# A change to a kernel

A Trainium2 kernel in raw Bass. Each change is traced through the code before it is run; then its result is given, and at the end why.

## The inputs

From the reference program:

~~~python
D_MODEL = 1024
BATCH = 1
SEQ = 256
DEPTH = 2
CHUNK = 64
N_A_LAYERS = DEPTH // 2
N_B_LAYERS = DEPTH - N_A_LAYERS
MIX_WIDTH = D_MODEL
MEM_TOKENS = 256
MEM_HEADS = 4
MEM_WIDTH = D_MODEL // 4
MEM_HEAD_DIM = MEM_WIDTH // MEM_HEADS
A_WIDTH = MIX_WIDTH - MEM_WIDTH
A_HEADS = 4
A_HEAD_DIM = A_WIDTH // A_HEADS
A_CONV = 4
B_HEAD_DIM = 64
B_HEADS = A_WIDTH // B_HEAD_DIM
B_WIDTH = B_HEADS * B_HEAD_DIM
BAND_CHUNKS = 9
BAND = BAND_CHUNKS * CHUNK
KV_PAD = BAND - CHUNK
MAX_REL = 128
REL_SIZE = MAX_REL + CHUNK
D_FF = ((8 * D_MODEL // 3 + 127) // 128) * 128
FFN_CONV = 3
A_IN = 4 * A_WIDTH + 2 * A_HEADS + MEM_WIDTH
B_IN = B_WIDTH + MEM_WIDTH
EPS = 1e-6
GRID_W = 64
CTX_LEN = 256
NA_HEADS = 8
NA_HEAD_DIM = 64
NA_WIDTH = NA_HEADS * NA_HEAD_DIM
NA_KH = 8
NA_KW = 16
HG_HEADS = 4
HG_KEY_DIM = 128
HG_VAL_DIM = 128
HG_KEY = HG_HEADS * HG_KEY_DIM
HG_VAL = HG_HEADS * HG_VAL_DIM
HG_CHUNK = 32
D_FF_2 = 2816
CONV_W = 3
N_EVEN = (DEPTH + 1) // 2
N_ODD = DEPTH // 2
def setup_inputs(seed=0):
    out = dict(first_inputs(seed))
    for name, value in second_inputs(seed + 1).items():
        if name != "x":
            out[name + "_2"] = value
    return out
def setup_inputs(seed=0):
    import zlib
    import numpy as np
    out = dict(_drawn_inputs(seed))
    spreads = {}
    factors = {'a_conv_b': 6.293,
     'ffn_conv_b': 3.687,
     'norm_mix_w_2': 4.556,
     'norm_ffn_w_2': 5.873,
     'na_rpb_2': 8.0,
     'hg_lb_logits_2': 8.0,
     'hg_norm_w_2': 8.0,
     'od_conv_b_2': 64.0,
     'ffn_conv_b_2': 8.0,
     'final_norm_w_2': 8.228}
    for name, (base, spread) in spreads.items():
        noise = np.random.default_rng([zlib.crc32(name.encode()), seed]).standard_normal(out[name].shape)
        drawn = base * np.exp(spread * noise) if base else spread * noise
        out[name] = __import__('jax').numpy.asarray(drawn.astype(out[name].dtype))
    for name, factor in factors.items():
        out[name] = (out[name] * factor).astype(out[name].dtype)
    return out
~~~

## The kernel

This version passes the check below. Parts that the changes do not touch are left out, as marked.

~~~python
import concourse.bass as bass
from concourse import mybir
from contextlib import ExitStack
FP = mybir.dt.float32
FR = mybir.dt.float32r
U32 = mybir.dt.uint32
ACT = mybir.ActivationFunctionType
ALU = mybir.AluOpType
AXX = mybir.AxisListType.X
P = 128
D = 1024
KB = D // P
T = 256
# ... lines 14 to 63 left out
    jobs, unit, number, banked, last, ada, seen, split = {}, 0, 0, 0, [], {}, 0, [0]
# ... lines 65 to 77 left out
        jobs[name] = out
# ... lines 79 to 83 left out
B_BEGUN = {n: (6, 7, 0, 1, 2, 3, 4) for n in range(2)}
# ... lines 85 to 125 left out
def build(nc, io, out):
    JN = JOBS
    with ExitStack() as ctx:
# ... lines 129 to 146 left out
        ones = sb("ones", [P, P])
# ... lines 148 to 150 left out
        var = sb("var", [P, T])
# ... lines 152 to 180 left out
        sq = area(arena_floats - KB * T, KB, T)
# ... lines 182 to 213 left out
        rs2 = area(12544, T)
# ... lines 215 to 237 left out
        def vc(name, c=0, n=1):
            at = VECS[name][0] + c
            return vec[:, at:at + n]
# ... lines 241 to 248 left out
        Dn = [psum(f"D{i}") for i in range(4)]
        M0 = psum("M0")
        N0 = psum("N0")
# ... lines 252 to 280 left out
        FB = {0: [L[0], L[1], Dn[2], Dn[3]], 1: [N0, Dn[1], L[0], L[1]], 2: [L[0], L[1], N0, L[0]]}
        def ffn_bank(i, r):
            return FB[i if isinstance(i, int) and i < 2 else 2][r]
        NARROW = ([Dn[0], Dn[1]], [Dn[2][:, 0:T], Dn[2][:, T:512]], [N0[:, 0:T], Dn[3][:, 0:T]])
        WIDE = ([Dn[0], Dn[1], L[0], L[1]], [Dn[2][:], Dn[3][:]], [N0[:, 0:T], m_rows])
        ld = {n: sem(f"ld_{n}") for n in ("x", "vec", "con", "gate", "ctx", "band", "nbias", "hcons")}
        raw_full = [sem(f"raw_full{i}") for i in range(RING)]
        ld_mem = [sem(f"ld_mem{i}") for i in range(4)]
        ld_first = [sem(f"ld_first{i}") for i in range(3)]
        raw_used = [sem(f"raw_used{i}") for i in range(RING)]
        unit_hi = sem("unit_hi")
        job_done, job_evac = sem("job_done"), sem("job_evac")
# ... lines 293 to 299 stand in the diff
            "ml_post", "ml_rv", "ml_rs", "ml_h", "mix_hi_done", "mix_lo_done", "ffn_half", "ffn_low", "ffn_free", "ffn_y", "ffn_h", "ffn_act", "hdh_done", "hdl_done", "down_done",
            "at_sc", "at_max", "at_exp", "at_nrm", "at_tp", "at_pt", "at_o", "hgf_sig", "hgq_silu",
            "lb_in", "lb_exp", "hg_fg", "hg_g", "hg_b", "hg_bd", "hg_e", "hg_kd", "hg_vb", "hg_att", "hg_kdt",
            "hg_am", "hg_u", "hg_st", "hg_o", "hg_sq", "hg_ss", "hg_rv", "hg_rs", "hg_h", "od_h")}
        MIX = {"memA": 2, "ml": 4, "memB": 6, "B": 12, "hg": 16, "na": 20, "od": 24}
# ... lines 305 to 319 left out
        def _(sp):
# ... lines 321 to 327 left out
            sp.dma_start(gw[:], io["gate"]).then_inc(ld["gate"], 16)
# ... lines 329 to 338 left out
            for k in range(KB):
                sp.wait_ge(R["t_done"], KB * N_FINAL + k + 1)
# ... lines 341 to 343 left out
        def _(gp):
            nc.gpsimd.memset(ones[:], 1.0).then_inc(R["ones_set"], 1)
            nc.gpsimd.memset(sc[:], 0.0).then_inc(R["sc_clear"], 1)
# ... lines 347 to 354 left out
            gp.wait_ge(R["rs_done"], 4)
# ... lines 356 to 360 left out
            gp.wait_ge(R["mix_lo_done"], MIX["hg"])
            gp.dma_start(nbias, io["nax"]).then_inc(ld["nbias"], 16)
        @block.scalar
        def _(act):
            A = nc.scalar
            made, stats, applied, copied = [0], [0], [0], [0]
# ... lines 367 to 371 left out
            def rows_out():
                name, j = MODS[copied[0]]
                if copied[0] % 4 == 3:
                    act.wait_ge(*used(j.unit))
                    if copied[0] > 3:
                        act.wait_ge(R["ada_turned"], copied[0] // 4)
                    A.activation(ada_row[:], m_rows, ACT.Copy).then_inc(R["ada_out"], 1)
# ... lines 379 to 384 left out
            def jobs(name, after=None):
                for n, j in enumerate(JOBS[name]):
                    upto(ahead(j.unit))
                    if after:
                        if LAST[j.unit] == j.number + 1:
                            upto(ahead(j.unit) + 1)
                        act.wait_ge(job_evac, j.banked + 1)
                        after(n, j)
            def square(src, i):
                A.activation(sq[:, 2 * i:2 * i + 2, :], src[:, 2 * i:2 * i + 2, :], ACT.Square) \
                    .then_inc(R["sq_done"], 1)
            def root(dst=rs[:]):
                stats[0] += 1
                act.wait_ge(R["rv_done"], stats[0])
                A.activation(dst, var[:], ACT.Sqrt).then_inc(R["rs_done"], 1)
            def stat(src, ready):
                for i in range(4):
                    act.wait_ge(*ready(i))
                    square(src, i)
                root()
            def apply(shift=None, col=0, before=None):
# ... lines 406 to 409 left out
                for k in range(KB):
                    act.wait_ge(R["t_done"], base + k + 1)
# ... lines 412 to 479 left out
            def ffn(name, f, func):
# ... lines 481 to 495 left out
                def gate(i):
# ... lines 497 to 545 left out
            for i in range(4):
                b2, c = slice(2 * i, 2 * i + 2), slice(512 * i, 512 * i + 512)
                act.wait_ge(ld_mem[i], 16)
                A.activation(h_hi[:, b2, T:512], t[:, b2, :], ACT.Copy).then_inc(R["ctx_hi"], 1)
# ... lines 550 to 553 left out
                A.activation(whi[0][:, c], raw[0][:, c], ACT.Copy).then_inc(R["piece_hi"] if i < 3 else unit_hi, 1)
# ... lines 555 to 569 left out
            def first_silu():
                act.wait_ge(ld["vec"], 16)
                act.wait_ge(R["sc_clear"], 1)
                A.activation(sc[:, :, 6:8], vc("cc", 0, 16).rearrange("p (k n) -> p k n", n=2), ACT.Silu) \
                    .then_inc(R["cc_ready"], 1)
# ... lines 575 to 623 left out
                A.activation(mix_hi[:, 3 * i:3 * i + 3, :], m_hm[:, 3 * i:3 * i + 3, :], ACT.Copy) \
                    .then_inc(R["mix_hi_done"], 1)
            upto(JOBS["a_out"][0].unit)
            act.wait_ge(ld["ctx"], 16)
# ... lines 628 to 635 stand in the diff
            upto(JOBS["ffn0"][2].unit)
            root()
            ffn("ffn0", 0, ACT.Silu)
            for i in range(4):
                act.wait_ge(R["x_ready"], i + 1)
                square(x, i)
                rows_hi(lambda k: vc("kv_g", k), i)
            for i in range(4):
                rows_hi(lambda k: vc("mix_g", KB + k), i, T)
            upto(JOBS["kv_v0"][0].unit)
            root()
            jobs("kv_k0")
# ... lines 648 to 650 left out
            def ctx_hi(k):
# ... lines 652 to 655 left out
            attention(T_B, len(T_A), 2, NARROW, BESIDE_B, extra={23 + k: (lambda k=k: ctx_hi(k)) for k in range(KB)})
            upto(JOBS["b_out"][2].unit)
            def b_rows(n, j):
                square(x, n)
                rows_hi(lambda k: vc("ffn_g", KB + k), n)
                upto(JOBS["b_out"][3].unit)
            jobs("b_out", b_rows)
            upto(JOBS["ffn1"][2].unit)
            root()
            ffn("ffn1", 1, ACT.Silu)
            for i in range(4):
                act.wait_ge(R["x_ready"], 4 + i + 1)
                square(x, i)
                for c in (2 * i, 2 * i + 1):
                    A.activation(sg[:, c, :], x[:, c, :], ACT.Square, scale=vc("fin_g", c)).then_inc(R["sg_done"], 1)
            root()
# ... lines 672 to 676 left out
            A.activation(rs2, v1, ACT.Sqrt, scale=EPS).then_inc(R["rs1_done"], 1)
# ... lines 678 to 686 left out
            for e in range(2 * HGH + 2):
# ... lines 688 to 730 left out
                if e >= 2 and e % 2 == 0:
                    h = e // 2 - 1
                    act.wait_ge(R["hg_o"], e)
                    A.activation(hf[1][:, h, 0:T], N0[:, 0:T], ACT.Copy).then_inc(R["hg_sq"], 1)
                    A.activation(hf[0][:, h, 0:T], N0[:, 0:T], ACT.Square).then_inc(R["hg_sq"], 1)
                if 1 < e <= 2 * HGH:
                    rows_out()
                if e >= 3 and e % 2 == 1:
                    h = (e - 3) // 2
                    act.wait_ge(R["hg_rv"], h + 1)
                    A.activation(rs[:], var[:], ACT.Sqrt).then_inc(R["hg_rs"], 1)
# ... lines 742 to 749 left out
            root()
            act.wait_ge(R["mod_ready"], 2)
            apply(lambda k: mod[:, 0, 24 + k, 0:1])
            ffn("ffn2", 2, ACT.Gelu)
# ... lines 754 to 758 left out
            root()
# ... lines 760 to 774 left out
            root()
            apply(lambda k: mod[:, 1, 24 + k, 0:1])
            ffn("ffn3", 3, ACT.Gelu)
            stat(x, ffn_parts(3))
# ... lines 779 to 785 stand in the diff
            def sync():
                dve.wait_ge(dve_step, steps[0])
            def lo(v):
                dve.wait_ge(unit_hi, SPLIT[v] + 1)
# ... lines 790 to 792 left out
            def upto(v):
                while made[0] <= min(v, NU - 1):
                    if made[0] not in ADA_UNITS:
                        lo(made[0])
                    made[0] += 1
            def bank(j):
                return L[j.banked % 2]
            def jobs(name, evac, after={}):
                for n, j in enumerate(JOBS[name]):
                    upto(ahead(j.unit))
                    dve.wait_ge(job_done, j.number + 1)
                    evac(n, j, bank(j)).then_inc(job_evac, 1)
                    if n in after:
# ... lines 806 to 811 stand in the diff
                step(V.tensor_scalar(var[:], N0[:, 0:T], 1.0 / dim, EPS, ALU.mult, ALU.add))
                sync()
                V.reciprocal(var[:], var[:]).then_inc(R["rv_done"], 1)
            def apply(g, src=None, dst=None, shift=None, col=0, before=None, to_h=True):
                src = x if src is None else src
                dst = t if dst is None else dst
                dve.wait_ge(R["rs_done"], stats[0])
                if before:
                    dve.wait_ge(job_done, before)
                for k in range(KB + 1):
                    if k < KB:
                        V.scalar_tensor_tensor(dst[:, k, :], src[:, k, :], g(k), rs[:], ALU.mult, ALU.mult) \
                            .then_inc(R["t_done"], 1)
                    if to_h and k:
                        q = k - 1
                        dve.wait_ge(R["h_hi_done"], rounded[0] + q + 1)
                        a, b = h_lo[:, q, col // T, :], h_hi[:, q, col:col + T].bitcast(FP)
                        if shift is None:
# ... lines 830 to 833 left out
                applied[0] += 1
                if to_h:
                    rounded[0] += KB
            def rows_lo(g, i, col=0):
                for c in (2 * i, 2 * i + 1):
                    dve.wait_ge(R["h_hi_done"], rounded[0] + c + 1)
                    V.scalar_tensor_tensor(h_lo[:, c, col // T, :], x[:, c, :], g(c), h_hi[:, c, col:col + T].bitcast(FP),
                                           ALU.mult, ALU.subtract).then_inc(R["h_lo_done"], 1)
                if i == 3:
                    rounded[0] += KB
# ... lines 844 to 858 left out
            def attention(tl, t0, g0, mixbase, banks, beside={}, evac=None, after={}):
# ... lines 860 to 862 left out
                for s in range(pairs + 2):
                    fillers = [(i, *beside.get(i, (None, None))) for i in (2 * s, 2 * s + 1)]
                    if s < pairs:
                        for i in (2 * s, 2 * s + 1):
# ... lines 867 to 869 left out
                            if a["bias"] is None:
# ... lines 871 to 897 left out
                    for i, kind, j in fillers:
                        if kind == 1:
                            dve.wait_ge(job_done, j.number + 1)
                            evac[j](bank(j)).then_inc(job_evac, 1)
                        if i in after:
                            after[i]()
                    if 0 <= s - 2 < pairs and s % 2:
                        gg = (s - 2) // 2
                        m = tl[4 * gg]["mix"]
# ... lines 907 to 913 stand in the diff
                    rows_lo(g, n)
                def evac(n, j, b):
                    if gate is None:
                        dst = x[:, 2 * n:2 * n + 2, :]
                        return V.tensor_tensor(dst, dst, pair(b[:]), ALU.add)
# ... lines 919 to 925 stand in the diff
                u0 = JOBS[name][-1].unit - 3 * NI + 1
                d0 = SPLIT[JOBS[name][0].unit]
                at = VECS["ffn_conv"][0] + 8 * NI * f
# ... lines 929 to 968 left out
                    V.tensor_tensor(f_h, f_h, f_s, ALU.mult).then_inc(R["ffn_h"], 1)
                def hidden(i, h_=hd_hi[:], l_=hd_lo[:]):
                    dve.wait_ge(R["hdh_done"], i + (f * NI + 1))
# ... lines 972 to 978 stand in the diff
                multiply(0)
                hidden(0)
                upto(u0 + 4)
# ... lines 982 to 986 left out
                n0 = steps[0]
                per = 5 if scaled else 7
                with dve.Fori(2, NI - 1) as i:
                    steps[0] = (i - 2) * per + n0
# ... lines 991 to 996 left out
                steps[0] = n0 + per * (NI - 3)
                made[0] = u0 + 3 * (NI - 1) + 1
# ... lines 999 to 1007 left out
                for n in range(4):
# ... lines 1009 to 1012 left out
                    if gate is None:
# ... lines 1014 to 1018 left out
                        if g is not None and n:
                            dve.wait_ge(R["x_ready"], 4 * f + n)
                            rows_lo(g, n - 1)
                    else:
                        for c in range(2):
                            dst = x[:, 2 * n + c, :]
                            ins = V.scalar_tensor_tensor(dst, Dn[n][:, c * T:c * T + T], gate(2 * n + c), dst,
# ... lines 1026 to 1031 left out
                if g is not None:
# ... lines 1033 to 1035 left out
            for i in range(4):
                b2, c = slice(2 * i, 2 * i + 2), slice(512 * i, 512 * i + 512)
                dve.wait_ge(R["ctx_hi"], i + 1)
                V.tensor_tensor(h_lo[:, b2, 1, :], t[:, b2, :], h_hi[:, b2, T:512].bitcast(FP), ALU.subtract) \
                    .then_inc(R["ctx_lo"], 1)
                if i < 3:
                    dve.wait_ge(R["piece_hi"], i + 1)
                else:
                    dve.wait_ge(unit_hi, 1)
                V.tensor_tensor(wlo[0][:, c], raw[0][:, c], whi[0][:, c].bitcast(FP), ALU.subtract) \
                    .then_inc(R["piece_lo"] if i < 3 else raw_used[0], 1)
            made[0] = 1
            V.memset(m_rows, 0.0).then_inc(R["rows_clear"], 1)
# ... lines 1049 to 1055 stand in the diff
            jobs("mv0", to_mkv(0, 1))
            def qk_conv(n, j, b):
                if n >= 2:
                    dve.wait_ge(R["q_silu"], n - 1)
# ... lines 1060 to 1069 left out
            def gate_rows():
                dve.wait_ge(R["gate_T"], 1)
                bias = vc("gate_b", 0, 2)[0:4].unsqueeze(2).to_broadcast([4, 2, T])
# ... lines 1073 to 1076 left out
            def gate_scans():
# ... lines 1078 to 1081 left out
                step(V.tensor_tensor_scan(g4[3], ones[0:4, 0:1].to_broadcast([4, T]), g4[1], 0.0, ALU.mult, ALU.add))
# ... lines 1083 to 1090 left out
            def gate_columns():
# ... lines 1092 to 1096 left out
                V.memset(m_rows, 0.0).then_inc(R["rows_clear"], 1)
# ... lines 1098 to 1120 left out
            def numerator(h):
# ... lines 1122 to 1132 left out
                step(V.scalar_tensor_tensor(ao[:, full, :], Dn[2][:, 0:T], vc("a_head", full), ao[:, full, :],
                                            ALU.mult, ALU.mult))
                step(V.scalar_tensor_tensor(ao[hp, half, :], Dn[2][hp, T:512], vc("a_head", half)[hp],
                                            ao[hp, half, :], ALU.mult, ALU.mult))
            def variance(h):
                dve.wait_ge(R["ml_ss"], h + 1)
                sync()
                V.scalar_tensor_tensor(m_v[:, h, :], N0[:, 0:T], 1.0 / MD, m_d2, ALU.mult, ALU.add) \
# ... lines 1141 to 1166 left out
            for i in range(2):
                b3 = slice(3 * i, 3 * i + 3)
                dve.wait_ge(R["ml_h"], 4 * i + 4)
                dve.wait_ge(R["mix_hi_done"], MIX["memA"] + i + 1)
                V.tensor_tensor(mix_lo[:, b3, :], m_hm[:, b3, :], mix_hi[:, b3, :].bitcast(FP), ALU.subtract) \
                    .then_inc(R["mix_lo_done"], 1)
            def modulation(layer, c0, c1, ready, gains, fin=None):
                dve.wait_ge(R["ada_turned"], 6 * layer + c1 // 8)
                bias = vc("ada_b", 48 * layer + c0, c1 - c0).unsqueeze(2).to_broadcast([P, c1 - c0, 2])
                step(V.tensor_tensor(mod[:, layer, c0:c1, :], m_cols[:, 48 * layer + c0:48 * layer + c1, :], bias, ALU.add))
                sync()
                for slot, blk, c, name, at in gains:
                    step(V.scalar_tensor_tensor(gain[:, slot, :], mod[:, layer, blk:blk + KB, c], 1.0,
                                                vc(name, at, KB), ALU.add, ALU.mult))
                sync()
                if fin is not None:
                    step(V.tensor_tensor(gain[:, fin, :], gain[:, fin, :], vc("fin_g", 0, KB), ALU.mult))
                    sync()
                V.tensor_copy(mod_mark[:], ones[:, 0:1]).then_inc(R["mod_ready"], 1)
# ... lines 1186 to 1199 stand in the diff
            def store_v(n):
                def run(b):
                    step(V.tensor_scalar(bv[:, 0, 256 * n:256 * n + 256], b[:, 0:T], rs_col[:, 0:1], None, ALU.mult))
# ... lines 1203 to 1207 left out
            jobs("kv_k0", lambda n, j, b: store_k(0)(b))
# ... lines 1209 to 1218 left out
            lg = vc("hg_lb", 0, 16).rearrange("p (l d h) -> p l d h", l=2, d=2)
# ... lines 1220 to 1223 left out
            def ctx_rows(k):
                if k >= 2:
                    c = k - 2
                    dve.wait_ge(R["h_hi_done"], rounded[0] + c + 1)
                    V.scalar_tensor_tensor(h_lo[:, c, 1, :], ctx_t[c % 2], mod[:, 0, c, 1:2],
                                           h_hi[:, c, T:512].bitcast(FP), ALU.add, ALU.subtract).then_inc(R["h_lo_done"], 1)
                    dve.wait_ge(R["h_lo_done"], rounded[0] + c + 1)
                if k < KB:
                    dve.wait_ge(ld["ctx"], 32)
                    dve.wait_ge(R["rs_done"], 2)
                    V.scalar_tensor_tensor(ctx_t[k % 2], ctxx[:, k, :], gain[:, 0, k:k + 1], rs2, ALU.mult, ALU.mult) \
                        .then_inc(R["ctx_t"], 1)
                if k == KB + 1:
                    rounded[0] += KB
            between = {22 + k: (lambda k=k: ctx_rows(k)) for k in range(KB + 2)}
            between[5] = lambda: dve.wait_ge(ld["band"], 16)
            attention(T_B, len(T_A), 2, MIX["ml"], NARROW, BESIDE_B, stores, between)
            upto(JOBS["b_out"][2].unit)
            residual("b_out", g=lambda k: vc("ffn_g", KB + k))
            ffn("ffn1", 1, CAUSAL3, scaled=False)
# ... lines 1244 to 1251 left out
            dve.wait_ge(R["ss_done"], stats[0] + 1)
            stats[0] += 1
# ... lines 1254 to 1257 left out
            V.reciprocal(var[:], var[:]).then_inc(R["rv_done"], 1)
# ... lines 1259 to 1298 left out
            def decays(e):
                d = e % 2
                dve.wait_ge(R["hg_g"], e + 1)
                order = (lambda ap: ap[:, ::-1]) if d else (lambda ap: ap)
# ... lines 1303 to 1358 left out
            for i in range(1, passes + 3):
# ... lines 1360 to 1381 left out
                if i >= 4 and i % 2 == 0:
                    dve.wait_ge(R["mix_hi_done"], MIX["B"] + h + 1)
                    V.tensor_tensor(mix_lo[:, 4 + h, :], hf[0][:, h, T:512], mix_hi[:, 4 + h, :].bitcast(FP),
                                    ALU.subtract).then_inc(R["mix_lo_done"], 1)
                if i >= 3 and i % 2:
# ... lines 1387 to 1390 left out
                    V.reciprocal(var[:], var[:]).then_inc(R["hg_rv"], 1)
# ... lines 1392 to 1404 left out
            def noise_columns():
                dve.wait_ge(R["ada_turned"], 10)
# ... lines 1407 to 1414 left out
            attention(T_N, len(T_A) + len(T_B), 10, MIX["hg"], WIDE, BESIDE_N,
                      {JOBS["e_nv1"][0]: lambda b: store_nv(3, None, b)})
            residual("e_out", lambda k: mod[:, 0, 16 + k, 0:1])
            stat()
            apply(lambda k: gain[:, 2, k:k + 1], shift=lambda k: mod[:, 0, 24 + k, 0:1])
            ffn("ffn2", 2, CENTRED3, lambda k: mod[:, 0, 40 + k, 0:1])
            stat()
# ... lines 1422 to 1428 left out
            def short_conv(n):
                dve.wait_ge(job_evac, JOBS["o_cu"][2 * n + 1].banked + 1)
                at = VECS["od_conv"][0] + 8 * n
                if n:
                    dve.wait_ge(R["mix_lo_done"], MIX["na"] + n)
# ... lines 1434 to 1437 left out
            def short_lo(n):
                dve.wait_ge(R["mix_hi_done"], MIX["na"] + n + 1)
# ... lines 1440 to 1451 left out
            residual("o_out", lambda k: mod[:, 1, 16 + k, 0:1])
            stat()
            apply(lambda k: gain[:, 4, k:k + 1], shift=lambda k: mod[:, 1, 24 + k, 0:1])
            modulation(1, 40, 48, 5, [])
            ffn("ffn3", 3, CENTRED3, lambda k: mod[:, 1, 40 + k, 0:1])
            stat()
            apply(lambda k: vc("fin_w2", k), to_h=False)
# ... lines 1459 to 1465 stand in the diff
                return ins
            def row_cols(src, k, c, n):
                if src == "mix":
                    return [q[:, k, c:c + n] for q in (mix_hi, mix_lo)]
                return [h_hi[:, k, c:c + n], h_lo[:, k, :, :] if n > T else h_lo[:, k, c // T, c % T:c % T + n]]
            def job(j, first=False, h_base=None, mixed=None, parts=(0, 1), order=range(KB), mid=None, begin=True, end=True,
# ... lines 1472 to 1475 left out
                if 0 in parts and begin:
                    if ready is None:
# ... lines 1478 to 1481 left out
                halves = (0,) if j.kind == "fm2" else parts
                def product(part, k, start, stop):
                    if j.kind in ("fm", "ffn"):
# ... lines 1485 to 1497 left out
                if first:
                    for n, k in enumerate(order):
                        if h_base is not None:
                            pe.wait_ge(R["h_lo_done"], h_base + k + 1)
                        if mixed is not None:
                            pe.wait_ge(R["mix_lo_done"], mixed(k))
                        if ready is not None:
                            ready(k)
                        for part in halves:
                            ins = product(part, k, begin and n == 0 and part == 0, end and n == len(order) - 1)
                        if mid and n == 5:
                            mid()
# ... lines 1510 to 1513 left out
                if 1 in parts and end:
                    ins.then_inc(job_done, 1)
            def jobs(name, fresh=False, after={}, mixed=None, order=range(KB), mid=None, begun={}):
                for n, j in enumerate(JOBS[name]):
                    rest = [k for k in order if k not in begun.get(n, ())]
                    job(j, n in begun or n == 0 and (fresh or mixed is not None), h_in[0] if fresh else None, mixed,
                        order=rest, mid=mid, begin=n not in begun)
                    if n == 0 and fresh:
                        h_in[0] += KB
                    if n in after:
                        after[n]()
            def turn(n):
                pe.wait_ge(R["ada_out"], n + 1)
                for c in range(2):
                    ins = mm(m_cols[:, 8 * n + c:8 * n + 8:2, :], ada_row[:, c * P:c * P + P], cn("fold"), start=True, stop=True)
                ins.then_inc(R["ada_turned"], 1)
            def modulate(n, first=False):
                v, u = MODS[n][1].unit, n % 4
                if u == 0 and not first:
                    turn(n // 4 - 1)
                pe.wait_ge(raw_full[v % RING], 16 * (v // RING + 1))
                for i in range(2):
                    for g in range(4):
                        k = 2 * g + i
                        ins = mm(m_rows[32 * g:32 * g + 8, :], sc[:, k, 6 - 2 * u:14 - 2 * u],
                                 raw[v % RING][:, k * 256:k * 256 + 256], start=i == 0 and u == 0, stop=i == 1 and u == 3)
                ins.then_inc(raw_used[v % RING], 1)
            def sums(i):
                pe.wait_ge(R["sq_done"], 4 * stats[0] + i + 1)
                for k in (2 * i, 2 * i + 1):
                    ins = mm(N0[:, 0:T], ones[:, 0:P], sq[:, k, :], start=k == 0, stop=k == KB - 1)
# ... lines 1545 to 1563 stand in the diff
                if lead:
                    job(beside[0][1], parts=(0,))
                for s in range(pairs + 2):
                    if s < pairs:
                        for i in (2 * s, 2 * s + 1):
# ... lines 1569 to 1573 left out
                            mm(SB_[g % len(SB_)][:, 0:a["w"]], a["q"], a["k"], start=True, stop=True) \
                                .then_inc(R["at_sc"], 1)
                    for i in (2 * s, 2 * s + 1)[lead and s == 0:]:
# ... lines 1577 to 1579 left out
                        elif kind == "part":
                            job(j[0], True, None, mixed, order=j[1], begin=j[2], end=False)
                        elif kind is not None:
                            job(j, parts=(kind,))
                        if i in after:
                            after[i]()
                    if 0 <= s - 2 < pairs:
# ... lines 1587 to 1592 left out
                        for kb in range(last + 1):
                            for c, a in enumerate(two):
                                q0 = a["qb"] * P
                                ins = mm(OB[(g0 + gg) % 2][a["pr"]:a["pr"] + 64, q0:q0 + P], a["v"][kb],
# ... lines 1597 to 1609 left out
            def boundary_sums(i):
                pe.wait_ge(R["sq_done"], 4 * stats[0] + i + 1)
                for k in (2 * i, 2 * i + 1):
                    mm(N0[:, 0:T], ones[:, 0:P], sq[:, k, :], start=k == 0, stop=k == KB - 1, skip_group_check=True)
                pe.wait_ge(R["sg_done"], 2 * i + 2)
                for k in (2 * i, 2 * i + 1):
                    ins = mm(N0[:, T:512], ones[:, 0:P], sg[:, k, :], start=False, stop=k == KB - 1, skip_group_check=True)
                if i == 3:
                    ins.then_inc(R["ss_done"], 1)
                    stats[0] += 1
            def ffn(name, f, mid=None, behind=sums):
# ... lines 1621 to 1623 left out
                def wide(w, bank, part, k):
                    mm(bank[:], w[0][:, k, part * P:part * P + P], h_all[:, k, 0:512],
                       start=k == 0, stop=False, skip_group_check=True)
                def rest(w, bank, part):
                    for k in range(KB):
                        ins = mm(bank[:, T:512], w[1][:, k, part * P:part * P + P], h_hi[:, k, 0:T],
# ... lines 1630 to 1633 left out
                def first_chunk():
# ... lines 1635 to 1637 left out
                    for k in range(KB):
                        pe.wait_ge(R["h_lo_done"], h_in[0] + k + 1)
                        for part in range(2):
                            wide(w, ffn_bank(0, part), part, k)
                        if mid and k == 5:
# ... lines 1643 to 1648 stand in the diff
                    w = weights(slot)
                    for part in range(2):
                        r = 2 * which + part
                        if isinstance(i, int) and i == 1 and part == 0 and which == 0:
                            pe.wait_ge(R["rv_done"], stats[0])
# ... lines 1654 to 1663 left out
                def down(r, i, first=False):
# ... lines 1665 to 1667 left out
                    w = [q[(w0 + r) % RING][:].rearrange("p (k n) -> p k n", n=D) for q in (whi, wlo)]
                    for kt in range(2):
                        for c in range(KB):
                            ins = mm3(Dn[c // 2][:, (c % 2) * T:(c % 2) * T + T],
                                      [q[:, kt, c * P:c * P + P] for q in w],
                                      [q[:, kt, :] for q in (hd_hi, hd_lo)],
                                      first and kt == 0 and c % 2 == 0, False)
                    ins.then_inc(job_done, 1)
                def last_down():
# ... lines 1677 to 1680 left out
                    w = [q[(w0 + r) % RING][:].rearrange("p (k n) -> p k n", n=D) for q in (whi, wlo)]
                    for c in range(KB):
# ... lines 1683 to 1688 left out
                        if c == 5 and behind:
                            behind(0)
# ... lines 1691 to 1696 left out
                down(1, 1, first=True)
# ... lines 1698 to 1706 left out
                if behind:
                    for n in (1, 2, 3):
                        behind(n)
            def first_ready(k):
                pe.wait_ge(R["ctx_lo"], k // 2 + 1)
                if k < 6:
                    pe.wait_ge(R["piece_lo"], k // 2 + 1)
                else:
# ... lines 1715 to 1721 stand in the diff
                pe.wait_ge(R["rows_clear"], 1)
                for i in range(2):
                    for g in range(4):
                        ins = mm(m_rows[32 * g:32 * g + 8, :], gw[:, 2 * g + i, :], t[:, 2 * g + i, :],
                                 start=i == 0, stop=i == 1)
                ins.then_inc(R["gate_parts"], 1)
            def gate_fold():
                pe.wait_ge(R["gate_copy"], 1)
                for which in range(2):
                    ins = mm(M0[0:4, which * T:which * T + T], cn("fold")[:, 4 * which:4 * which + 4], ada_row[:],
                             start=True, stop=True)
                ins.then_inc(R["gate_T"], 1)
            jobs("a_qm", fresh=True, after={0: gate_products})
# ... lines 1735 to 1743 left out
            def scores(h):
# ... lines 1745 to 1747 left out
                mm(Dn[1][:, 0:T], sel, g_row[0:4, 4, :], start=True, stop=True)
                mm(Dn[1][:, T:512], sel, g_row[0:4, 5, :], start=True, stop=True)
                for sb_, (c, w) in enumerate(((0, T), (T, P))):
                    q0 = T - w
                    mm(Dn[0][:, c:c + w], ak[:, full, sb_ * P:sb_ * P + P], aq[:, full, q0:T],
                       start=True, stop=False)
                    ins = mm(Dn[0][:, c:c + w], ak[hp, half, sb_ * P:sb_ * P + P], aq[hp, half, q0:T],
                             start=False, stop=True)
                ins.then_inc(R["ml_s"], 1)
            def weighted(dst, lhs):
                mm(dst, lhs(0), m_p[:, 0:T], start=True, stop=False)
                return mm(dst[:, P:T], lhs(1), m_p[:, T:T + P], start=False, stop=True)
            pe.wait_ge(R["em_ready"], 1)
            pe.wait_ge(R["q_silu"], 6)
            pe.wait_ge(R["cc_ready"], 1)
            pe.wait_ge(R["rows_clear"], 2)
            pe.wait_ge(R["mix_lo_done"], MIX["memA"])
            scores(0)
            job(JOBS["a_o"][1])
            for h in range(MH):
# ... lines 1768 to 1776 left out
                weighted(Dn[3][:, 0:T], lambda s: ones[:, 0:P]).then_inc(R["ml_num"], 1)
                if h < 2:
                    job(JOBS["a_o"][2], parts=(h,))
                pe.wait_ge(R["ml_sq"], 2 * h + 2)
                mm(N0[:, 0:T], ones[:, 0:P], m_sq[:, 0, :], start=True, stop=False)
                mm(N0[:, 0:T], ones[hp, 0:P], m_sq[hp, 1, :], start=False, stop=True).then_inc(R["ml_ss"], 1)
                modulate(2 * h, h == 0)
                modulate(2 * h + 1)
            jobs("mk1")
# ... lines 1786 to 1795 stand in the diff
                ins = mm(Dn[2][:, tb:tb + 1], rs[0:1, tb * P:tb * P + P], ones[0:1, 0:1], start=True, stop=True)
            ins.then_inc(R["rs_turn"], 1)
            def b_mixed(k):
                return MIX["memB"] + k + 1 if k < 6 else MIX["ml"] + k - 5
# ... lines 1800 to 1807 stand in the diff
                ba, bb = L[ja.banked % 2], L[jb.banked % 2]
                def still(half, k):
                    return [q[:, k, half * P:half * P + P] for q in w]
# ... lines 1811 to 1814 left out
                pe.wait_ge(R["h_lo_done"], h_in[0])
# ... lines 1816 to 1819 left out
                for k in range(KB):
                    pe.wait_ge(R["h_lo_done"], h_in[0] + k + 1)
# ... lines 1822 to 1826 left out
                h_in[0] += KB
# ... lines 1828 to 1832 left out
            def head_sums(h):
                pe.wait_ge(R["hg_sq"], 2 * h + 2)
                mm(N0[:, T:512], ones[:, 0:P], hf[0][:, h, 0:T], start=True, stop=True).then_inc(R["hg_ss"], 1)
            for e in range(2 * HGH):
                h, d = e // 2, e % 2
                pe.wait_ge(R["hg_kd"], e + 1)
                for tb in range(2):
                    mm(Dn[0][:, tb * P:tb * P + P], s_k[d][:, tb * P:tb * P + P], s_q[d][:, tb * P:tb * P + P],
# ... lines 1841 to 1855 left out
                for tb in range(2):
                    mm(Dn[1][:, 0:P], s_kt[:, 2 + tb, :], hv[:, 2 + tb, h * P:h * P + P], start=tb == 0,
                       stop=tb == 1)
                for tb in range(2):
                    ins = mm(Dn[2 + tb][:], s_kt[:, tb, :], s_vb[:, tb, :], start=True, stop=True)
# ... lines 1861 to 1881 left out
            pe.wait_ge(R["mix_lo_done"], MIX["hg"])
# ... lines 1883 to 1898 left out
def kernel(**inputs):
# ... lines 1900 to 1903 left out
    def rows(m):
        return np.ascontiguousarray(m.T.reshape(KB, P, -1).transpose(1, 0, 2))
# ... lines 1906 to 1925 left out
    late = np.concatenate([ada[0][8:], ada[1]])
# ... lines 1927 to 1953 left out
    parts = {
# ... lines 1955 to 1989 left out
    late = (np.arange(384) // 64 == 1) | (np.arange(384) // 64 == 5)
# ... lines 1991 to 2010 left out
~~~

## The check

Each version is built for the chip and then run in the instruction-level simulator with its race detector on. The run must end, and the outputs must be finite and agree with the reference within bounds. A version can fail by a data race, a semaphore race, a deadlock, NaN or inf, wrong values, a read of memory that it has not written, or a refusal by the build. The simulator fills memory that was never written with NaN and refuses most reads of bytes that still belong to an earlier tile.

## Change 1, to the kernel above

~~~diff
--- before.py
+++ after.py
@@ -293,7 +293,7 @@
         out_done = sem("out_done")
         dve_step, act_step = sem("dve_step"), sem("act_step")
         R = {n: sem(n) for n in (
-            "ones_set", "sc_clear", "cc_ready", "rows_clear", "ada_out", "ada_turned", "ctx_hi", "ctx_lo", "piece_hi", "piece_lo", "sq_done", "ss_done", "rv_done", "rs_done", "t_done",
+            "ones_set", "sc_clear", "cc_ready", "rows_clear", "ada_out", "ada_turned", "ctx_hi", "ctx_lo", "piece_hi", "piece_lo", "sq_done", "ss_part", "ss_copy", "ss_done", "rv_done", "rs_done", "t_done",
             "h_hi_done", "h_lo_done", "rs_turn", "ctx_t", "sg_done", "v1_done", "rs1_done", "x_ready", "mod_ready", "q_silu", "o_sig",
             "gate_parts", "gate_copy", "gate_T", "gate_in", "gate_e", "gate_l", "row_ready", "em_exp", "em_ready",
             "acol_T", "acol_ready", "ml_s", "ml_arg", "ml_e", "ml_mask", "ml_p", "ml_num", "ml_sq", "ml_ss",
@@ -628,8 +628,9 @@
             for i in range(4):
                 square(t, i)
             jobs("mv1")
-            root(rs2)
             def a_rows(n, j):
+                if n == 0:
+                    root(rs2)
                 square(x, n)
                 rows_hi(lambda k: vc("ffn_g", k), n)
             jobs("a_out", a_rows)
@@ -779,7 +780,7 @@
         @block.vector
         def _(dve):
             V = nc.vector
-            steps, made, stats, applied, rounded = [0], [0], [0], [0], [0]
+            steps, made, stats, applied, rounded, gathered = [0], [0], [0], [0], [0], [0]
             def step(ins):
                 ins.then_inc(dve_step, 1)
                 steps[0] = steps[0] + 1
@@ -806,6 +807,10 @@
                         after[n]()
             def pair(ap):
                 return ap.rearrange("p (a b) -> p a b", b=T)
+            def gather():
+                gathered[0] += 1
+                dve.wait_ge(R["ss_part"], gathered[0])
+                V.tensor_copy(var[:], N0[:, 0:T]).then_inc(R["ss_copy"], 1)
             def stat(dim=D):
                 dve.wait_ge(R["ss_done"], stats[0] + 1)
                 stats[0] += 1
@@ -907,7 +912,7 @@
                         dve.wait_ge(R["mix_hi_done"], mixbase + gg + 1)
                         V.tensor_tensor(mix_lo[:, m, :], OB[(g0 + gg) % 2], mix_hi[:, m, :].bitcast(FP),
                                         ALU.subtract).then_inc(R["mix_lo_done"], 1)
-            def residual(name, gate=None, g=None):
+            def residual(name, gate=None, g=None, behind_first=None):
                 def rows(n):
                     upto(JOBS[name][-1].unit)
                     dve.wait_ge(job_evac, JOBS[name][n].banked + 1)
@@ -919,7 +924,10 @@
                     d = [x[:, 2 * n + c, :] for c in range(2)]
                     step(V.scalar_tensor_tensor(d[0], b[:, 0:T], gate(2 * n), d[0], ALU.mult, ALU.add))
                     return V.scalar_tensor_tensor(d[1], b[:, T:512], gate(2 * n + 1), d[1], ALU.mult, ALU.add)
-                jobs(name, evac, {} if g is None else {n: (lambda n=n: rows(n - 1)) for n in range(1, 4)})
+                hooks = {} if g is None else {n: (lambda n=n: rows(n - 1)) for n in range(1, 4)}
+                if behind_first:
+                    hooks[0] = behind_first
+                jobs(name, evac, hooks)
                 if g is not None:
                     rows(3)
             def ffn(name, f, offsets, gate=None, scaled=True, g=None):
@@ -972,7 +980,8 @@
                     V.tensor_tensor(l_, f_h, h_.bitcast(FP), ALU.subtract).then_inc(R["hdl_done"], 1)
                 upto(u0 + 2)
                 if not scaled:
-                    stat()
+                    gather()
+                    stat(32 * D)
                     dve.wait_ge(R["rs_done"], stats[0])
                 convolve(0)
                 upto(u0 + 3)
@@ -1049,7 +1058,8 @@
             upto(1)
             def to_mkv(layer, which):
                 return lambda n, j, b: V.tensor_copy(mkv[:, layer, which, :], b[:])
-            stat()
+            gather()
+            stat(32 * D)
             jobs("mk0", to_mkv(0, 0))
             dve.wait_ge(ld["vec"], 16)
             apply(lambda k: vc("mix_g", k))
@@ -1186,14 +1196,15 @@
                 dve.wait_ge(R["mod_ready"], ready)
             jobs("mk1", to_mkv(1, 0))
             jobs("mv1", to_mkv(1, 1))
-            stat()
+            gather()
             modulation(0, 0, 16, 1, [(0, 8, 1, "mix_w2", 0), (1, 8, 0, "mix_w2", 0)], fin=1)
-            residual("a_out", g=lambda k: vc("ffn_g", k))
+            residual("a_out", g=lambda k: vc("ffn_g", k), behind_first=lambda: stat(32 * D))
             ffn("ffn0", 0, CAUSAL3, scaled=False, g=lambda k: vc("kv_g", k))
             for i in range(4):
                 rows_lo(lambda k: vc("mix_g", KB + k), i, T)
             upto(JOBS["kv_v0"][0].unit)
-            stat()
+            gather()
+            stat(32 * D)
             dve.wait_ge(R["rs_done"], stats[0])
             def store_k(n):
                 return lambda b: V.tensor_tensor(bk[:, 2 * n:2 * n + 2, :], pair(b[:]), over_rows(rs[:]), ALU.mult)
@@ -1459,7 +1470,7 @@
         @block.tensor
         def _(pe):
             mm = nc.tensor.matmul
-            stats, h_in = [0], [0]
+            stats, parts, h_in = [0], [0], [0]
             def mm3(dst, w, h, start, stop):
                 for n, (a, b) in enumerate(((0, 0), (0, 1), (1, 0))):
                     ins = mm(dst, w[a], h[b], start=start and n == 0, stop=stop and n == 2, skip_group_check=True)
@@ -1545,19 +1556,28 @@
                 if i == 3:
                     ins.then_inc(R["ss_done"], 1)
                     stats[0] += 1
-            def stat():
-                for i in range(4):
-                    sums(i)
-            def last_sums():
-                sums(2)
-                sums(3)
-            def residual(name, mixed, order=range(KB), late=False, begun={}):
+            def partial_sums():
+                for i in range(2):
+                    for g in range(4):
+                        if i == 0:
+                            pe.wait_ge(R["sq_done"], 4 * stats[0] + g + 1)
+                        ins = mm(N0[32 * g:32 * g + 32, 0:T], ones[:, 0:32], sq[:, 2 * g + i, :],
+                                 start=i == 0, stop=i == 1)
+                ins.then_inc(R["ss_part"], 1)
+                parts[0] += 1
+            def fold_sums():
+                pe.wait_ge(R["ss_copy"], parts[0])
+                mm(N0[:, 0:T], ones[:, 0:P], var[:], start=True, stop=True).then_inc(R["ss_done"], 1)
+                stats[0] += 1
+            def residual(name, mixed, order=range(KB), begun={}, after=None):
                 if name == "e_out":
                     pe.wait_ge(R["mix_lo_done"], MIX["na"])
-                first = 2 if begun else 1
-                jobs(name, after={first: lambda: sums(0), first + 1: lambda: sums(1)}, mixed=mixed, order=order, begun=begun)
-                if not late:
-                    last_sums()
+                if after is None:
+                    after = {1: lambda: sums(0), 2: lambda: sums(1)}
+                jobs(name, after=after, mixed=mixed, order=order, begun=begun)
+                if after and 1 in after:
+                    sums(2)
+                    sums(3)
             def attention(tl, t0, g0, mixbase, banks, beside={}, after={}, mixed=None, lead=False):
                 pairs = len(tl) // 2
                 SB_, PT_, OB = banks
@@ -1643,6 +1663,8 @@
                             mid()
                     for part in range(2):
                         rest(w, ffn_bank(0, part), part)
+                    if mid:
+                        fold_sums()
                     h_in[0] += KB
                 def chunk(unit_used, slot, i, which):
                     pe.wait_ge(*unit_used)
@@ -1715,7 +1737,8 @@
                     pe.wait_ge(*used(0))
             job(JOBS["mk0"][0], True, ready=first_ready)
             pe.wait_ge(R["ones_set"], 1)
-            stat()
+            partial_sums()
+            fold_sums()
             jobs("mv0")
             def gate_products():
                 pe.wait_ge(ld["gate"], 16)
@@ -1786,10 +1809,12 @@
             turn(1)
             jobs("mv1")
             pe.wait_ge(R["ml_post"], MH)
-            stat()
-            residual("a_out", lambda k: MIX["memA"] + (k // 3 + 1 if k < 6 else 0), [6, 7, 0, 1, 2, 3, 4, 5], late=True)
-            ffn("ffn0", 0, last_sums, behind=None)
-            jobs("kv_k0", fresh=True, mid=stat)
+            partial_sums()
+            residual("a_out", lambda k: MIX["memA"] + (k // 3 + 1 if k < 6 else 0), [6, 7, 0, 1, 2, 3, 4, 5],
+                     after={0: fold_sums})
+            ffn("ffn0", 0, partial_sums, behind=None)
+            jobs("kv_k0", fresh=True, mid=partial_sums)
+            fold_sums()
             jobs("b_qm", fresh=True)
             pe.wait_ge(R["rs_done"], stats[0])
             for tb in range(2):
@@ -1800,8 +1825,8 @@
             attention(T_B, len(T_A), 2, MIX["ml"], NARROW, BESIDE_B, mixed=b_mixed, lead=True)
             turn(3)
             h_in[0] += KB
-            residual("b_out", b_mixed, [6, 7, 0, 1, 2, 3, 4, 5], late=True, begun=B_BEGUN)
-            ffn("ffn1", 1, last_sums, behind=boundary_sums)
+            residual("b_out", b_mixed, [6, 7, 0, 1, 2, 3, 4, 5], begun=B_BEGUN, after={})
+            ffn("ffn1", 1, partial_sums, behind=boundary_sums)
             def split_entry(ja, jb):
                 s = weight_slot(ja.unit)
                 w = [r[s][:].rearrange("p (k n) -> p k n", n=256) for r in (whi, wlo)]
~~~

### Trace

1. The diff in order.
- Semaphores `ss_part` and `ss_copy` are added to `R`.
- ACT: `root(rs2)` moves from before `jobs("a_out", a_rows)` into `a_rows` at `n == 0`.
- DVE: new `gather` copies `N0[:, 0:T]` into `var`. It is placed before `stat(32 * D)` in five spots: mk0, mv1/a_out, ffn0, kv_k0 and ffn1.
- DVE: `residual` gains `behind_first` as hook 0.
- PE: `stat` and `last_sums` go. `partial_sums` (quadrants of N0, reading `sq`) and `fold_sums` (all of `N0[:, 0:T]`, reading `var`) come. `residual` loses `late` and gains `after`.
- PE: `first_chunk` calls `fold_sums` if `mid` is set, and the calls at mk0, a_out, ffn0, kv_k0, b_out and ffn1 change.

2. Is the arithmetic right? In `partial_sums`, quadrant g receives `ones[:, 0:32]`.T times sq[2g], then adds sq[2g+1]. Each of its 32 rows holds the sum over 256 channels. `fold_sums` sums all 128 rows of `var`: 32 × (S0+S1+S2+S3) = 32 × total. `stat(32 * D)` multiplies by 1/(32·1024), which gives total/1024. The mean is unchanged, and a power-of-two factor costs no precision.

3. Are the accumulation flags right? For i=0, g=0..3 each matmul has start. For i=1 each accumulates. The Trainium skill's PSUM page says that a `first_mm` clears only the bank in the quadrants it writes, so the start at g=1 leaves quadrant 0's bits alone. Outputs begin at 0, 32, 64 and 96 with M=32, so each fills its quadrant exactly. All 128 rows of N0 are written before `gather` reads them. `gate_products` has the same loop form with 8 rows. K is 128 for all of them, so only column tiles differ, and those may share a bank on disjoint partitions.

4. Are the operands legal? `var` is SBUF [128, 256] from the same `sb` call form as `ones`, and `rs` already meets `ones` in a matmul. The copy PSUM to SBUF on DVE has one PSUM input. Output width 256 stays within a bank.

5. Do the counts match? `ss_part` increments: mk0, mv1, ffn0 `mid`, kv_k0 `mid`, ffn1 `mid`, five in all. There are five gathers, waiting for 1..5, and five folds, at mk0, a_out hook 0, ffn0, after kv_k0, and ffn1. `jobs` hands `mid` to every job, but the printed call of it sits under `if first:`, and only n=0 is first for kv_k0. `parts[0]` is 1..5 at the respective folds. `ss_done` rises once per fold, and `stats` on PE rises there too. The sq waits: mk0 1..4, mv1 5..8, ffn0 9..12 (stats is 2 after the a_out fold), kv_k0 13..16, ffn1 17..20. ACT squares in that order.

6. Is N0 safe between partial, copy and fold? The copy waits on `ss_part`, carried by the last of eight matmuls. The TensorE page says that matmuls complete in order, so this covers all eight. `fold_sums` waits `ss_copy`, carried by the copy itself. In between, PE runs a_out job 0, the rest of chunk 0, or kv_k0; these use the L banks (`FB[0]` starts with L[0], L[1]). Chunk 1 uses N0 through `FB[1]`, but only after `pe.wait_ge(R["rv_done"], stats[0])`, with `stats` raised by the fold already. No engine is on N0 at once with another there.

7. Is `var` safe? `gather` overwrites it. Earlier readers are ACT's Sqrt, PE's fold and DVE's own `reciprocal`, which the Sqrt follows. At mv1, `apply` has waited `rs_done` 1. At ffn0, `ss_part` 3 needs `sq_done` 9.., which ACT issues after `root(rs2)` on its FIFO queue. At kv_k0, `convolve` was preceded by a wait on `rs_done`; at ffn1, the kv wait on `rs_done` came first. The following `tensor_scalar` into `var` waits `ss_done`, which is fold's completion, so the fold's read is over.

8. Is `sq` overwritten too soon now that ACT's root moved? In `a_rows` at n=0 the order is `root(rs2)`, then `square(x, 0)`. The root waits `rv_done` 2, which follows fold 2, which follows partial 2. The squares of `t` have been read. For ffn0, partial reads all of `sq` at k==5; ACT's next squares come after its `root()` and `ffn`. The removed `sums(0)` and `sums(1)` of a_out and b_out took their `sq_done` waits with them; `partial_sums` repeats them per g at i==0.

9. Can the a_out handshake lock? PE: partial 2, a_out job 0, then fold waits `ss_copy` 2. DVE: mv1 evacuations, gather, `modulation` waits `ada_turned` 2, which `turn(0)` and `turn(1)` give before mv1 on PE. Then evacuation 0 (`job_evac`), then hook 0: `stat` waits `ss_done` 2. ACT: waits `job_evac` for job 0, then root waits `rv_done` 2. The chain is PE job 0, DVE evacuation, PE fold, DVE stat, ACT root, with no arc back. DVE's `upto(ahead(...))` at n=0 needs ACT's `upto` of the same unit, which ACT runs before its own wait. `hooks[0]` replaces nothing, since the `g` hooks are 1..3.

10. Can the other folds lock? mk0: PE waits for the copy; DVE first does `upto(1)`, needing ACT's unit 1. ACT's lines there are partly left out; nothing printed makes unit 1 wait on mv0. ffn0 and ffn1: DVE does `upto(u0 + 2)` before the gather, while PE holds after `rest` of unit u0. Freeing a slot for u0+2 needs unit u0+2−RING; RING's value is left out. ACT already does `upto(JOBS["ffn0"][2].unit)` before its root. Formerly PE could also run `which` = 1 before blocking on `rv_done`; a cycle from the earlier block would need u0+1 to be required, that is a ring of one slot, which `(w0 + r) % RING` over several units excludes. kv_k0: DVE now evacuates only after the fold that follows all of kv_k0. `store_k(0)` ignores n and fills one pair of columns, so it is one job; two L banks suffice.

11. Other readers of moved results: `rs2` is read in `ctx_rows` after `rs_done` 2, still the second root. Default `after` in `residual` keeps sums 0 and 1 behind jobs 1 and 2 and adds 2 and 3, as e_out and o_out need. `after={0: fold_sums}` and `{}` both skip the tail. The PE-side uses of the deleted `stat` that are printed are all replaced; the left-out lines near the end need none, since `behind=sums` and `residual` supply those sums. The two added semaphores sit in a list of around a hundred.

12. Weighing: no fault followed through. The riskiest access is fold's overwrite of N0 against the copy; `pe.wait_ge(R["ss_copy"], parts[0])` closes it. What remains is the slot order in left-out lines around ffn's first chunk. The forecast is a pass.

Verdict before the run: it passes the check (chance of passing: 87 in 100).

### Result

The version passed the check. It also gave the right result on a Trainium2 chip.

## Why change 1 passed

A near version deadlocked:

~~~text
DeadlockException: Deadlock detected!
simulate(): machine quiescent with 12 timeline(s) still parked — deadlock:
  Core 0: DVE waits for ACT, ACT waits for DVE.
  The program has branches, so an instruction said to be still to come may never run.
  Core 0: DVE is stuck at I-2099 (TensorTensor, kernel.py:791): unit_hi (Sem121) is 19 and must be >= 20. ACT I-346 (Activation, kernel.py:371) would add 1, but comes 2 instructions after I-343, where ACT is stuck; 99 more instructions would add to it.
[cut]
~~~

From that version to this one:

~~~diff
--- before.py
+++ after.py
@@ -629,6 +629,7 @@
                 square(t, i)
             jobs("mv1")
-            root(rs2)
             def a_rows(n, j):
+                if n == 0:
+                    root(rs2)
                 square(x, n)
                 rows_hi(lambda k: vc("ffn_g", k), n)
~~~

The weak point is ACT's wait for `rv_done` 2. In the new order that value comes late: PE runs a_out job 0 and then `fold_sums`, DVE evacuates job 0, and only after both does DVE's hook `stat(32 * D)` raise `rv_done`. Before evacuating job 0, DVE calls `upto(ahead(j.unit))`, and its `lo` waits for ACT to raise `unit_hi`. ACT must therefore round that unit before it blocks in `root(rs2)`.

The passing version does so. ACT's `jobs` runs `upto(ahead(j.unit))` and waits for `job_evac` first, and only then calls `after`, where `if n == 0:` runs the root.

The near version called `root(rs2)` ahead of `jobs("a_out", a_rows)`. DVE then waited for `unit_hi` to reach 20 while it was 19, and the ACT instruction that would raise it, I-346, lay 2 instructions behind I-343. The message, as cut, does not print the wait of I-343. It must be that root: the root's move is the only difference between the versions, all that ACT issues before it is the same in both, and with the move the run ends.

Before change 1 the early root was safe, because PE's `stat()` and DVE's `stat()` both preceded a_out and needed nothing from job 0. The rule comes from the code: an in-order engine must issue what the other engine needs to reach the awaited increment before it waits for that increment.

The trace in hindsight. The forecast was right. Step 9 decided it: ACT "runs before its own wait" the rounding that DVE needs at n=0, which is the very order the near version lacked. One link of its chain is not a dependency: PE's fold waits only on `ss_copy`, which DVE gives before it evacuates job 0, so the fold does not follow the evacuation. DVE's `stat` follows both, so the conclusion stands. Its counts hold on recount: five partials, gathers and folds; `sq_done` 1 to 20 in fours; `ada_turned` 2.

Step 10 rested on left-out lines, namely the value of RING and part of ACT's path near mk0 and the ffn first chunk. The body of ACT's `upto`, on which step 9 leans, is left out too. The simulator run settles those doubts about deadlock in this build, and the separate chip run gave the right result. No chip run of the near version is given.

To carry over. When a statistic is delayed until after a job's evacuation, check that the engine waiting for the statistic first issues every weight-rounding step which that evacuation itself waits for.
